# A change to a kernel

A Trainium2 kernel in Tile. Each change is traced through the code before it is run; then its result is given, and at the end why.

## The inputs

From the reference program:

~~~python
D_MODEL = 1024
BATCH = 1
SEQ = 512
DEPTH = 1
GRID_W = 64
CTX_LEN = 256
ATTN_HEADS = 8
ATTN_KV_HEADS = 2
ATTN_GROUP = ATTN_HEADS // ATTN_KV_HEADS
ATTN_HEAD_DIM = 64
WINDOW = 128
ATTN_BLOCK = 128
ROPE_BASE = 10000.0
DN_HEADS = 4
DN_HEAD_DIM = 128
DN_CONV = 5
DN_CHUNK = 64
ATTN_Q_W = ATTN_HEADS * ATTN_HEAD_DIM
ATTN_KV_W = ATTN_KV_HEADS * ATTN_HEAD_DIM
DN_W = DN_HEADS * DN_HEAD_DIM
MIX_W = ATTN_Q_W + DN_W
D_IN = ATTN_Q_W + 2 * ATTN_KV_W + 4 * DN_W + 4 * DN_HEADS
IN_SPLITS = (ATTN_Q_W, ATTN_Q_W + ATTN_KV_W, ATTN_Q_W + 2 * ATTN_KV_W,
             ATTN_Q_W + 2 * ATTN_KV_W + 3 * DN_W, ATTN_Q_W + 2 * ATTN_KV_W + 4 * DN_W)
PEER_HEADS = 8
PEER_N_KEYS = 128
PEER_EXPERTS = PEER_N_KEYS ** 2
PEER_KEY_HALF = 128
PEER_TOPK = 16
PEER_BLOCK = 128
DEEPNORM_ALPHA = (2 * DEPTH) ** 0.25
DEEPNORM_BETA = (8 * DEPTH) ** -0.25
LN_EPS = 1e-6
NEG_INF = -1e30
kernel_name = "hybrid_swa_gdn_peer_dit_layer"
_drawn_inputs = setup_inputs
def setup_inputs(seed: int = 0) -> dict:
    key = jax.random.key(seed)
    ks = jax.random.split(key, 22)
    d = D_MODEL
    def nrm(k, shape, s):
        return jax.random.normal(k, shape, jnp.float32) * s
    dt = jnp.exp(jax.random.uniform(ks[9], (DEPTH, 2, DN_HEADS), jnp.float32,
                                    minval=math.log(1e-3), maxval=math.log(1e-1)))
    return {
        "x": nrm(ks[0], (BATCH, SEQ, d), 1.0),
        "c": nrm(ks[1], (BATCH, d), 1.0),
        "ctx": nrm(ks[2], (BATCH, CTX_LEN, d), 1.0),
        "c_ctx": nrm(ks[3], (d,), 1.0),
        "w_ada": nrm(ks[4], (DEPTH, d, 6 * d), d ** -0.5),
        "b_ada": nrm(ks[5], (DEPTH, 6 * d), 0.02),
        "w_in": nrm(ks[6], (DEPTH, d, D_IN), d ** -0.5),
        "conv_w": nrm(ks[7], (DEPTH, DN_CONV, 3 * DN_W), DN_CONV ** -0.5),
        "a_log": jnp.log(jax.random.uniform(ks[8], (DEPTH, 2, DN_HEADS), jnp.float32,
                                            minval=1.0, maxval=16.0)),
        "dt_bias": dt + jnp.log(-jnp.expm1(-dt)),
        "sink": nrm(ks[10], (DEPTH, ATTN_HEADS), 0.5),
        "dn_norm_w": 1.0 + nrm(ks[11], (DEPTH, DN_HEAD_DIM), 0.02),
        "w_out": nrm(ks[12], (DEPTH, MIX_W, d), MIX_W ** -0.5 * DEEPNORM_BETA),
        "ln1_g": 1.0 + nrm(ks[13], (DEPTH, d), 0.02),
        "ln1_b": nrm(ks[14], (DEPTH, d), 0.02),
        "peer_wq": nrm(ks[15], (DEPTH, d, PEER_HEADS * 2 * PEER_KEY_HALF), d ** -0.5),
        "peer_sub_keys": nrm(ks[16], (DEPTH, 2, PEER_N_KEYS, PEER_KEY_HALF), PEER_KEY_HALF ** -0.5),
        "peer_u": nrm(ks[17], (DEPTH, PEER_EXPERTS, d), d ** -0.5),
        "peer_v": nrm(ks[18], (DEPTH, PEER_EXPERTS, d), DEEPNORM_BETA),
        "ln2_g": 1.0 + nrm(ks[19], (DEPTH, d), 0.02),
        "ln2_b": nrm(ks[20], (DEPTH, d), 0.02),
    }
def setup_inputs(seed=0):
    import zlib
    import numpy as np
    out = dict(_drawn_inputs(seed))
    spreads = {}
    factors = {'sink': 8.0, 'dn_norm_w': 4.209, 'ln2_g': 2.84, 'ln2_b': 2.949}
    for name, (base, spread) in spreads.items():
        noise = np.random.default_rng([zlib.crc32(name.encode()), seed]).standard_normal(out[name].shape)
        drawn = base * np.exp(spread * noise) if base else spread * noise
        out[name] = jnp.asarray(drawn.astype(out[name].dtype))
    for name, factor in factors.items():
        out[name] = (out[name] * factor).astype(out[name].dtype)
    return out
~~~

## The kernel

This version passes the check below. Parts that the changes do not touch are left out, as marked.

~~~python
import numpy as np
import concourse.bass as bass
import concourse.tile as tile
from concourse import mybir
import concourse._compat as _compat
def _warn_once_fixed(msg, *args, **kwargs):
    kwargs.pop("level", None)
_compat.warn_once_per_call_stack = _warn_once_fixed
_compat.log.warn_once_per_call_stack = _warn_once_fixed
F32 = mybir.dt.float32
F16 = mybir.dt.float16
BF16 = mybir.dt.bfloat16
I32 = mybir.dt.int32
U32 = mybir.dt.uint32
AF = mybir.ActivationFunctionType
OP = mybir.AluOpType
AX = mybir.AxisListType
D = 1024
T = 512
TC = 256
TA = T + TC
KT = D // 128
ALPHA = 2.0 ** 0.25
EPS = 1e-6
NEG = -1e30
WS = 64.0
PASS = ((0, 0), (0, 1), (1, 0))
C_IDENT, C_TRI, C_NGC, C_NGS, C_RPERM, C_ONES, C_BAND = 0, 1, 3, 5, 7, 8, 9
NC128 = 11
KB = 256
class Ev:
    def __init__(self):
        self.t = None
class Res:
    def __init__(self, items=()):
        self.q = [(0.0, n, i) for n, i in enumerate(items)]
        self.n = len(self.q)
    def give(self, t, item):
        self.n += 1
        self.q.append((t, self.n, item))
        self.q.sort(key=lambda e: e[:2])
class _Task:
    __slots__ = ("gen", "prio", "ready", "join", "pend", "pe")
    def __init__(self, gen, prio, ready):
        self.gen, self.prio, self.ready, self.join, self.pend = gen, prio, ready, 0.0, None
        self.pe = -1.0
class Driver:
    def __init__(self):
        self.free = dict.fromkeys(("PE", "DVE", "ACT", "POOL", "DMA"), 0.0)
        self.ready, self.blocked = [], []
    def add(self, gen, prio=0.0, at=0.0):
        t = _Task(gen, prio, at)
        self._advance(t, None)
# ... lines 54 to 60 left out
        _, res, n = p
# ... lines 62 to 126 left out
def get(res, n=1):
    return ("get", res, n)
def put(res, *items):
    return ("put", res) + items
def p16(n, m=1):
    return ("PE", m * max(0.027, n / 2400.0 + 0.0025))
def p32(n, m=1):
    return ("PE", m * max(0.107 * X["f32"], n * 0.429 * X["f32"] / 512))
def ptr32(m):
    return ("PE", 0.109 * m)
def dv(n, p=0, x=1):
    return ("DVE", 0.068 + n * 1.042e-3 / x + 0.062 * p)
def ac(n, p=0, sb=0):
    return ("ACT", 0.051 + 0.042 * sb + n * 0.833e-3 + 0.093 * p)
def pl(n):
    return ("POOL", 0.1 + 2.2e-3 * n)
def dm(nbytes):
    return ("DMA", nbytes / 360e3)
def later(step):
    return step + ("a",)
X = {'ch': 6.003, 'gt': 9.96, 'ka': 8.11, 'qa': 6.094, 'z': 11.34, 'ad2': 9.268, 'wo': 14.584, 'a1': 5.91, 'a2': 9.456, 'a0': 11.162, 'a3': 12.86, 'o1': 11.964, 'o2': 11.022, 'o0': 14.074, 'o3': 13.159, 'p00': 3.837, 'p01': 4.65, 'p10': 3.269, 'p11': 4.66, 'p20': 2.311, 'p21': 3.974, 'p30': 4.68, 'p31': 5.696, 'p40': 3.96, 'p41': 9.258, 'p50': 8.615, 'p51': 6.158, 'vg': 4.405, 'ga': 4.19, 'k': 5.652, 'v': 3.161, 'q': 5.8, 'cs': 6, 'ro': 6.055, 'vi': 3.515, 'hx': 3.581, 'lPE': 0.19, 'lDVE': 0.184, 'lACT': 0.18, 'lPOOL': 0.13, 'lDMA': 2.0, 'win': 0.177, 'f32': 2.175}
def layer(tc, io, dbg=None):
    nc = tc.nc
    V, A, G, PE = nc.vector, nc.scalar, nc.gpsimd, nc.tensor
# ... lines 151 to 153 left out
    def mm(out, l, r, start, stop):
        PE.matmul(out, lhsT=l, rhs=r, start=start, stop=stop, skip_group_check=True)
    apool = tc.tile_pool(name="arena", bufs=1)
    ppool = tc.tile_pool(name="psum", bufs=1, space=bass.MemoryType.PSUM)
    dpool = tc.tile_pool(name="scratch", bufs=1, space=bass.MemoryType.DRAM)
    with apool as ap_, ppool as pp_, dpool as dp_, tc.manual_schedule():
        _body(tc, nc, V, A, G, PE, io, dbg, drv, sync, mm, ap_, pp_, dp_)
def _body(tc, nc, V, A, G, PE, io, dbg, drv, sync, mm, ap_, pp_, dp_):
    ARENA = int(207.5 * KB)
    arena = ap_.tile([128, ARENA], F32, name="arena")
    banks = [pp_.tile([128, 512], F32, name=f"bank{i}") for i in range(8)]
    modrow = dp_.tile([4, D], F32, name="modrow")
    def reg(kb, shape, dt=F32):
        n = int(np.prod(shape))
        o = int(round(kb * KB))
        words = n if dt != F16 and dt != BF16 else (n + 1) // 2
        assert o + words <= ARENA, (kb, shape)
        a = arena[:, o:o + words]
        if dt != F32:
            a = a.bitcast(dt)
        if len(shape) == 1:
            return a
        names = "abcd"[:len(shape)]
        return a.rearrange(f"p ({' '.join(names)}) -> p {' '.join(names)}",
                           **{c: s for c, s in zip(names[1:], shape[1:])})
    class Bump:
        def __init__(self, kb, end):
            self.o, self.end = kb, end
        def __call__(self, shape, dt=F32):
            r = reg(self.o, shape, dt)
            w = int(np.prod(shape)) * (2 if dt in (F16, BF16) else 4)
            self.o += ((w + 31) // 32 * 32) / 1024.0
            assert self.o <= self.end + 1e-9, (self.o, self.end)
            return r
    def bk(b, shape, dt=F32):
        a = b if dt == F32 else b.bitcast(dt)
        n = int(np.prod(shape))
        a = a[:, 0:n]
        if len(shape) == 1:
            return a
        names = "abc"[:len(shape)]
        return a.rearrange(f"p ({' '.join(names)}) -> p {' '.join(names)}",
                           **{c: s for c, s in zip(names[1:], shape[1:])})
    def bc(ap, *shape):
        return ap.to_broadcast([128] + list(shape))
    def b4(ap):
        return ap[:, None, :].to_broadcast([128, 4, 128])
    def dump(name, ap):
        if name in dbg:
            sync.dma_start(dbg[name], ap)
    C = Bump(0, 17)
    cst = C([NC128, 128])
    m16 = C([15, 128], F16)
    cc = C([KT, 2])
    sT = C([KT, 2])
    modT = C([16, 2])
    c1024 = C([128])
    identb = C([128], BF16)
# ... lines 212 to 223 left out
    sm4 = Res([C([64]) for _ in range(2)])
    ident = cst[:, C_IDENT]
    ident16 = m16[:, 14]
    tri = [cst[:, C_TRI + d] for d in range(2)]
    ngc = [cst[:, C_NGC + d] for d in range(2)]
    ngs = [cst[:, C_NGS + d] for d in range(2)]
    B = Bump(17, 69)
    khT = B([4, TA])
    qhT = B([4, T])
    ktd, vtd = [dp_.tile([6, 128, 4, 128], F32, name=n) for n in ("ktd", "vtd")]
    zsd = dp_.tile([4, 128, T], F32, name="zsd")
    B = Bump(69, 101)
    qhl = [B([4, T], F16) for _ in range(2)]
    kzhl = [[B([TA], F16) for _ in range(2)] for _ in range(2)]
    vahl = [B([6, 128], F16) for _ in range(2)]
    Pslots = Res([B([640]) for _ in range(2)])
    PTslots = Res([B([2, 5, 128], F16) for _ in range(2)])
    oa_ = B([8, 64])
    B = Bump(69, 101)
    w0 = B([KT, 144])
    w0h = [B([KT, 144], F16) for _ in range(2)]
    mod1 = B([2048])
    bA = B([2048])
    hfs = Res([reg(49 + 2 * i, [512]) for i in range(10)])
    hhl = [reg(101, [KT, TA], F16), reg(113, [KT, TA], F16)]
    mix = [[reg(101 + 4 * t + 2 * j, [KT, 128], F16) for j in range(2)] for t in range(4)]
    o_acc = reg(61, [4, 4, 128])
    wst = Res([reg(125 + 4 * i, [KT, 128]) for i in range(2)])
    whl = Res([(reg(133 + 4 * i, [KT, 128], F16), reg(135 + 4 * i, [KT, 128], F16)) for i in range(2)])
    raws = Res([reg(141 + 3.125 * i, [774]) for i in range(2)])
    accs = Res([reg(147.25 + 3.125 * i, [770]) for i in range(2)])
    Sbuf = [[reg(178.5 + 2 * (2 * d + i), [4, 128]) for i in range(2)] for d in range(2)]
    rbuf = [[reg(kb + 2 * d, [4, 128]) for kb in (186.5, 145.5)] for d in range(2)]
    rsl = [Res([]), Res([])]
    vbuf = [reg(190.5 + 2 * d, [4, 128]) for d in range(2)]
    gtb = reg(143, [4, 128])
    oscr = reg(145, [128])
    x_sb = reg(154.5, [4, D])
    ctx_sb = reg(170.5, [2, D])
    adas = [reg(178.5 + 8 * i, [4, 512]) for i in range(3)]
    ada_first = Res(adas + [reg(17 + 8 * i, [4, 512]) for i in range(3)])
    ada = Res([])
    adacc = [[reg(kb, [512]), reg(90, [512])] for kb in (202.5, 37)]
    adab = Res([reg(92, [512])])
    cs = reg(86, [2, T])
    def unit(*kbs):
        return [reg(kb, [4, 128]) for kb in kbs]
    def solve_slot(kb, ky, kz):
        return dict(a16=reg(kb, [4, 128], F16), p=reg(kb + 1, [4, 128], F16), y=reg(ky, [4, 128], F16),
                    z=reg(kz, [4, 128], F16), z32=reg(kb, [4, 128]))
    units = Res([])
    units_early = [unit(*[kb + 2 * i for i in range(5)]) for kb in (154.5, 164.5)]
    units_ada, units_late = unit(*[194.5 + 2 * i for i in range(5)]), unit(*[125 + 2 * i for i in range(5)])
    solves = Res([])
    solves_early = solve_slot(174.5, 176.5, 177.5)
    solves_ada = solve_slot(204.5, 206.5, 100)
    units_mid, solves_mid = unit(*[39 + 2 * i for i in range(5)]), solve_slot(49, 51, 52)
    solves_late = [solve_slot(kb, kb + 2, kb + 3) for kb in (135, 139)]
    pj = tr = gp4 = at3 = Res(banks[0:7])
    obk = Res(banks[7:8])
    def rsqrt(v, r, a):
        n = v.shape[-1]
        yield dv(n)
        V.tensor_scalar(r.bitcast(U32), v.bitcast(U32), 1, None, op0=OP.logical_shift_right)
        yield dv(n)
        V.tensor_scalar(r.bitcast(I32), r.bitcast(I32), -1.0, float(0x5F3759DF), op0=OP.mult, op1=OP.add)
        for _ in range(3):
# ... lines 291 to 296 left out
    def bnhalf(w, src, i):
        V.bn_stats(w[:, 6 * i:6 * i + 6], src[:, i * 512:(i + 1) * 512])
# ... lines 299 to 303 left out
        V.tensor_scalar(v, v, EPS, None, op0=OP.add)
        yield dv(1)
        V.tensor_scalar(r.bitcast(U32), v.bitcast(U32), 1, None, op0=OP.logical_shift_right)
# ... lines 307 to 311 left out
        for _ in range(3):
# ... lines 313 to 316 left out
    def stats(src):
        w = yield get(sm)
        for i in range(2):
            yield later(dv(512))
            bnhalf(w, src, i)
        yield ("join",)
        yield from moments(w)
        return w
    def fetch(dst, src, nbytes, to, key, ev):
        yield dm(128 * nbytes)
        sync.dma_start(dst, src)
        to[key] = dst
        yield ("set", ev)
    ev_c0, ev_c1 = Ev(), Ev()
    ev_mod, ev_xn = Ev(), [Ev() for _ in range(6)]
    ev_xs = [Ev() for _ in range(6)]
    ev_rstd = Ev()
    ev_hT = Ev()
    rst6 = C([6])
    tmp6 = C([6])
    def t_const0():
        yield dm(8000)
        sync.dma_start(cc, io["cc"])
        yield dm(8192)
        sync.dma_start(bA[0:2], io["b_ada"][None, 0:2048].to_broadcast([2, 2048]))
        yield ac(16)
        A.activation(sT, cc, AF.Silu)
        yield ("set", ev_c0)
    def t_pads():
        for _, _, r in list(raws.q):
            for o in (0, 514, 772):
                yield pl(2)
                G.memset(r[:, o:o + 2], 0.0)
    def t_const1():
        yield dm(128 * 512)
        sync.dma_start(ident, io["cst"][:, C_IDENT])
        yield ("set", ev_c1)
    ev_c2 = Ev()
    def t_const2():
        yield dm(128 * (NC128 - 1) * 512)
        sync.dma_start(cst[:, 1:NC128], io["cst"][:, 1:NC128])
        yield dm(128 * 15 * 256)
        sync.dma_start(m16, io["m16"])
        yield dm(128 * 240)
        sync.dma_start(convw, io["convw"])
        for i, n in enumerate(("a_log", "dt_bias", "sink")):
            yield dm(4096)
            sync.dma_start(gpar[:, i], io[n][None, :].to_broadcast([128, 8]))
        yield dm(512)
        sync.dma_start(dnw, io["dnw"])
        yield pl(128)
        G.tensor_scalar(c1024, ident, 1024.0, None, op0=OP.mult)
        yield pl(128)
        G.tensor_copy(identb, ident)
        yield pl(256)
        G.tensor_copy(bandb[:, 0:2], cst[:, C_BAND:C_BAND + 2])
        yield pl(128)
        G.tensor_scalar(bandb[:, 2], ident, NEG, None, op0=OP.mult)
        yield pl(8)
        G.tensor_scalar(nsink, gpar[:, 2], -1.0, None, op0=OP.mult)
        yield ("set", ev_c2)
    xn = [x_sb[:, t] if t < 4 else ctx_sb[:, t - 4] for t in range(6)]
    def t_x(t):
# ... lines 380 to 397 left out
            V.tensor_scalar(xn[t], xn[t], mean6[:, t:t + 1], rst6[:, t:t + 1], op0=OP.subtract, op1=OP.mult)
        else:
            yield ac(D, 2, 1)
            A.activation(xn[t], xn[t], AF.Identity, scale=rst6[:, t:t + 1], bias=nmr6[:, t:t + 1])
        yield ("set", ev_xn[t])
    def t_rstd():
        for t in range(6):
            yield ev_xs[t]
        yield from rsqrt(var6, rst6, tmp6)
        yield dv(6)
        V.scalar_tensor_tensor(nmr6, mean6, -1.0, rst6, op0=OP.mult, op1=OP.mult)
        yield ("set", ev_rstd)
    def ada_load(ct, hf, slot):
        yield dm(128 * 8192)
        sync.dma_start(slot, io["w_ada"][ct, :, hf * 4:hf * 4 + 4])
    def t_ada1():
        evs = {}
        def load(ct, hf):
            s = yield get(ada_first)
            yield from ada_load(ct, hf, s)
            evs[ct, hf][1] = s
            yield ("set", evs[ct, hf][0])
        def turn(ct, b, ev):
            yield dv(512)
            V.tensor_tensor(mod1[0:2, ct * 512:(ct + 1) * 512], b[0:2], bA[0:2, ct * 512:(ct + 1) * 512], op=OP.add)
            yield put(pj, b)
            yield ev_c1
            yield ptr32(4)
            for i in range(ct * 4, ct * 4 + 4):
                PE.transpose(mps[:, i], mod1[0:2, i * 128:(i + 1) * 128], ident[0:2, 0:2])
            yield ("set", ev)
        left = []
        for ct in range(4):
            for hf in range(2):
                evs[ct, hf] = [Ev(), None]
        for ct in range(4):
            for hf in range(2):
                yield ("spawn", load(ct, hf), 1 + 0.01 * (ct * 2 + hf))
        yield ev_c0
        mb = yield get(obk)
        mps = bk(mb, [16, 2])
        for ct in range(4):
            b = yield get(pj)
            ps = bk(b, [512])
            for hf in range(2):
                yield evs[ct, hf][0]
                w = evs[ct, hf][1]
                yield p32(512, 4)
                for k in range(4):
                    mm(ps[0:2], sT[:, hf * 4 + k], w[:, k], hf + k == 0, hf + k == 4)
                yield put(ada_first, w)
            ev = Ev()
            yield ("spawn", turn(ct, b, ev), 1)
            left.append(ev)
        for ev in left:
            yield ev
        yield later(dv(16))
        V.tensor_copy(modT[:, 0:8], mps[:, 0:8])
        yield dv(16)
        V.tensor_scalar(modT[:, 8:16], mps[:, 8:16], 1.0, None, op0=OP.add)
        yield ("join",)
        yield put(obk, mb)
        for w in adas:
            yield put(ada, w)
        yield ("set", ev_mod)
    ev_ada2 = Ev()
    AD2 = X["ad2"]
    def t_ada2():
        yield ev_hT
        yield ev_c2
        evs = {}
        def load(ct, hf):
            s = yield get(ada)
            yield from ada_load(4 + ct, hf, s)
            evs[ct, hf][1] = s
            yield ("set", evs[ct, hf][0])
        for ct in range(8):
            for hf in range(2):
                evs[ct, hf] = [Ev(), None]
                yield ("spawn", load(ct, hf), AD2 + 0.01 * (ct * 2 + hf))
        evr = [Ev() for _ in range(8)]
        def row(ct, acc, ev):
            bias = yield get(adab)
            yield dm(2048)
            sync.dma_start(bias[0:1], io["b_ada"][None, 2048 + ct * 512:2048 + (ct + 1) * 512])
            b = yield get(obk)
            yield p32(512)
            mm(b[0:1], cst[:, C_ONES, 0:1], acc, True, True)
            yield dv(512)
            V.tensor_tensor(acc[0:1], b[0:1], bias[0:1], op=OP.add)
            yield put(obk, b)
            yield put(adab, bias)
            yield dm(2048)
            sync.dma_start(modrow[ct // 2, (ct % 2) * 512:(ct % 2 + 1) * 512][None, :], acc[0:1])
            yield ("set", ev)
        for ct in range(8):
            if ct > 1:
                yield evr[ct - 2]
            acc = adacc[ct % 2]
            for hf in range(2):
                yield evs[ct, hf][0]
                w = evs[ct, hf][1]
                for k in range(4):
                    s = sT[:, hf * 4 + k, 0:1]
                    if k % 2:
                        dst = w[:, k] if hf + k > 1 else acc[1]
                        yield ac(512, 1, 1)
                        A.activation(dst, w[:, k], AF.Copy, scale=s)
                        if hf + k > 1:
                            yield later(pl(512))
                            G.tensor_tensor(acc[1], acc[1], w[:, k], op=OP.add)
                    else:
                        yield later(dv(512, 1))
                        if hf + k == 0:
                            V.tensor_scalar(acc[0], w[:, k], s, None, op0=OP.mult)
                        else:
                            V.scalar_tensor_tensor(acc[0], w[:, k], s, acc[0], op0=OP.mult, op1=OP.add)
                yield ("join",)
                yield put(ada, w)
            yield pl(512)
            G.tensor_tensor(acc[0], acc[0], acc[1], op=OP.add)
            yield ("spawn", row(ct, acc[0], evr[ct]), 1)
        for ev in evr:
            yield ev
        yield ("set", ev_ada2)
        yield put(units, units_ada)
        yield ev_va
        yield put(solves, solves_ada)
    hT_left = [16]
    acc_early = reg(94, [770])
    ev_hk = [[Ev(), Ev()] for _ in range(KT)]
    def t_hT(k, lat):
        tiles = range(4) if lat else range(4, 6)
        o, n, j = (0, T, 0) if lat else (T, TC, 1)
        for t in tiles:
            yield ev_xn[t]
        b = yield get(pj)
        yield ptr32(n // 128)
        for i, t in enumerate(tiles):
            PE.transpose(b[:, i * 128:(i + 1) * 128], xn[t][:, k * 128:(k + 1) * 128], ident)
        yield ev_mod
        hf = yield get(hfs)
        yield later(ac(n, 2))
        A.activation(hhl[0][:, k, o:o + n], b[:, :n], AF.Identity, scale=modT[:, 8 + k, j:j + 1], bias=modT[:, k, j:j + 1])
        if k % 2 and not lat:
            yield later(ac(n, 2))
            A.activation(hf[:, :n], b[:, :n], AF.Identity, scale=modT[:, 8 + k, j:j + 1], bias=modT[:, k, j:j + 1])
        else:
            yield later(dv(n, 2))
            V.tensor_scalar(hf[:, :n], b[:, :n], modT[:, 8 + k, j:j + 1], modT[:, k, j:j + 1], op0=OP.mult, op1=OP.add)
        yield ("join",)
        yield put(pj, b)
        if k % 2:
            yield pl(n)
            G.tensor_tensor(hhl[1][:, k, o:o + n], hf[:, :n], hhl[0][:, k, o:o + n], op=OP.subtract)
        else:
# ... lines 554 to 558 left out
        if hT_left[0] == 0:
# ... lines 560 to 564 left out
            for o in (0, 514, 772):
                yield later(pl(2))
                G.memset(r3[:, o:o + 2], 0.0)
            yield ("join",)
            yield put(raws, r3)
            yield put(accs, reg(56.125, [770]))
    NW, NWF = 21, 2
    evD, evW, Wt, Wst = [Ev() for _ in range(NW)], [Ev() for _ in range(NW)], {}, {}
    ev_w0 = Ev()
    def t_w0():
        yield dm(128 * KT * 144 * 4)
        sync.dma_start(w0, io["w_in0"])
        yield ac(KT * 144, 0, 1)
        A.activation(w0h[0], w0, AF.Copy, scale=WS)
        yield dv(KT * 144)
        V.scalar_tensor_tensor(w0h[1], w0, WS, w0h[0], op0=OP.mult, op1=OP.subtract)
        yield ("set", ev_w0)
    def t_wdma(tis):
        if tis[0]:
            yield evD[tis[0] - 1]
        for ti in tis:
            s = yield get(wst)
            yield ("spawn", fetch(s, io["w_int"][ti], 4096, Wst, ti, evD[ti]), 1.5 if ti < NWF else 4)
    def t_wsplit(tis):
        for ti in tis:
            yield evD[ti]
            hl = yield get(whl)
            s = Wst[ti]
            yield ac(1024, 0, 1)
            A.activation(hl[0], s, AF.Copy, scale=WS)
            yield dv(1024)
            V.scalar_tensor_tensor(hl[1], s, WS, hl[0], op0=OP.mult, op1=OP.subtract)
            yield put(wst, s)
            Wt[ti] = hl
            yield ("set", evW[ti])
    ev_gb = Ev()
    def t_vg():
        yield ev_w0
        yield ev_hT
        for t in range(6):
            b = yield get(pj)
            ps = bk(b, [144])
            for k0 in range(0, KT, 4):
# ... lines 608 to 612 left out
            yield later(ac(128))
            A.activation(vahl_f[:, t], ps[:, 0:128], AF.Copy, scale=1.0 / WS)
            yield dv(16)
            V.tensor_scalar(gb[:, t], ps[:, 128:144], 1.0 / WS, None, op0=OP.mult)
            yield ("join",)
            yield put(pj, b)
        yield ("set", ev_gb)
        yield ev_mod
        yield later(ac(768, 0, 1))
        A.activation(vahl[0], vahl_f, AF.Copy)
        yield ("join",)
        yield pl(768)
        G.tensor_tensor(vahl[1], vahl_f, vahl[0], op=OP.subtract)
        yield ("set", ev_va)
# ... lines 627 to 643 left out
        A.activation(u2, u2, AF.Ln, bias=1.0)
        yield dv(96)
        V.scalar_tensor_tensor(u2, u, 0.0, u2, op0=OP.max, op1=OP.add)
# ... lines 647 to 661 left out
        V.tensor_scalar(ngam.rearrange(fl, d=2), gps[:, 0:2], -1.0, None, op0=OP.mult)
        yield later(ac(48))
        A.activation(egt.rearrange(fl, d=2), gps[:, 2:4], AF.Exp)
        yield dv(48)
        V.tensor_tensor(kds.rearrange(fl, d=2), gps[:, 2:4], ngam.rearrange(fl, d=2), op=OP.add)
# ... lines 667 to 669 left out
        V.tensor_tensor(nbg, ngam, lb, op=OP.add)
# ... lines 671 to 678 left out
        ps = b[:, :n]
# ... lines 680 to 695 left out
    ev_kd = [Ev() for _ in range(4)]
    def store(dst, acc, n, ev):
        yield dm(128 * 512 * n)
        sync.dma_start(dst, acc[:, 0:128 * n].rearrange("p (a b) -> p a b", a=n))
        yield put(accs, acc)
        yield ("set", ev)
    ev_lat = [Ev() for _ in range(12)]
    def evac(dst, b, n, ev, bank):
        yield ac(n)
        A.activation(dst, b[:, :n], AF.Copy, scale=1.0 / WS)
        yield put(bank, b)
        yield ("set", ev)
# ... lines 708 to 713 left out
        bank = obk if ti == 0 else pj
# ... lines 715 to 732 left out
        acc = yield get(accs)
# ... lines 734 to 801 left out
    def t_cs():
        yield ev_mod
        yield dm(128 * 4096)
        sync.dma_start(cs, io["cossin"])
        yield ("set", ev_cs)
    ev_kz = Ev()
    ev_qa = [Ev() for _ in range(4)]
    def rope(raw, b2):
        yield ("PE", 0.858)
        mm(b2, cst[:, C_RPERM], raw, True, True)
        t2 = yield get(raws)
        yield dv(T)
        V.tensor_tensor(t2[:, 0:T], b2, cs[:, 1], op=OP.mult)
        yield pl(T)
        G.tensor_tensor(raw, raw, cs[:, 0], op=OP.mult)
        yield dv(T)
        V.tensor_tensor(raw, raw, t2[:, 0:T], op=OP.add)
        yield put(raws, t2)
# ... lines 820 to 825 left out
        acc = yield get(accs)
# ... lines 827 to 858 left out
        acc = yield get(accs)
# ... lines 860 to 886 left out
        acc = yield get(accs)
# ... lines 888 to 892 left out
    def t_att0():
        for ev in [ev_ada2, ev_conv, ev_kz, ev_va, ev_c2] + ev_qa:
            yield ev
        held = yield get(accs, 3)
        yield put(accs, *[a for a in held if a is not acc_early])
        yield ("set", ev_att0)
# ... lines 899 to 916 left out
        for res, item, ev in ((units, units_mid, ev_um), (solves, solves_mid, ev_sm)):
# ... lines 918 to 936 left out
        at, keb, kd, pt, qe = un
# ... lines 938 to 943 left out
        def mask(i, last):
            mm(g1, identb, bandb[:, None, i].to_broadcast([128, 4, 128]), False, last)
# ... lines 946 to 967 left out
        V.tensor_tensor(at, at, kk, op=OP.mult)
        yield put(gp4, b2)
        yield pl(512)
        G.tensor_tensor(at, at, b4(ident), op=OP.add)
# ... lines 972 to 1067 left out
    def t_vin(d):
        yield ev_ada2
        for h in range(4):
            yield ev_v[h]
        yield put(rsl[d], rbuf[d][0])
        for s in range(6):
            r = yield get(rsl[d])
            yield ("spawn", fetch(r, vtd[order[d][s]], 2048, vin, (s, d), ev_vin[s, d]), 4)
    def t_chain(d):
        yield ev_ada2
        S = None
        for s in range(6):
# ... lines 1080 to 1149 left out
            S = Sn
        yield ("set", ev_chain[d])
    gsl = Res([gtb])
    def put_mix(k0, c, src):
        hi, lo = mix[c]
        yield ac(512)
        A.activation(hi[:, k0:k0 + 4], src, AF.Copy)
        yield dv(512)
        V.tensor_tensor(lo[:, k0:k0 + 4], src, hi[:, k0:k0 + 4], op=OP.subtract)
# ... lines 1159 to 1172 left out
        on = o_acc[:, c]
# ... lines 1174 to 1177 left out
        ps = bk(b, [4, 128])
# ... lines 1179 to 1182 left out
        V.scalar_tensor_tensor(gt, ps, dnw, gt, op0=OP.mult, op1=OP.mult)
# ... lines 1184 to 1191 left out
    TORD = (1, 2, 0, 3)
    def t_attn(i):
# ... lines 1194 to 1197 left out
        lo = max(i - 1, 0)
# ... lines 1199 to 1210 left out
        left = [8]
# ... lines 1212 to 1215 left out
        def head(s, t):
# ... lines 1217 to 1246 left out
            P = yield get(Pslots)
# ... lines 1248 to 1264 left out
            PT = yield get(PTslots)
# ... lines 1266 to 1308 left out
        V.tensor_tensor(dd, dd, es, op=OP.add)
# ... lines 1310 to 1316 left out
        ps = bk(b, [4, 128])
# ... lines 1318 to 1331 left out
    rows = {n: reg(kb, [D]) for n, kb in (("gt1", 33), ("ln1_g", 125), ("ln1_b", 129), ("sc2", 17), ("sh2", 21))}
    xsl = Res([])
    h2hl = [reg(154.5 + 8 * j, [KT, T], F16) for j in range(2)]
    SLOT = {1: 0, 2: 1, 0: 2, 3: 3}
    TILE = {v: k for k, v in SLOT.items()}
    x1d = dp_.tile([T, D], F32, name="x1d")
    h2d = dp_.tile([T, D], F32, name="h2d")
    ev_wo, ev_rows, ev_khall = [Ev(), Ev()], Ev(), Ev()
    ev_h2 = [Ev() for _ in range(4)]
    def t_wo():
        yield ev_p1
        def load(g, hf, k0, ev):
            s = yield get(wost)
            yield dm(128 * 4096)
            sync.dma_start(s, io["w_out"][hf, :, 4 * g + k0:4 * g + k0 + 2])
            w = wo[g][hf]
            yield ac(1024, 0, 1)
            A.activation(w[0][:, k0:k0 + 2], s, AF.Copy, scale=WS)
            yield dv(1024)
            V.scalar_tensor_tensor(w[1][:, k0:k0 + 2], s, WS, w[0][:, k0:k0 + 2], op0=OP.mult, op1=OP.subtract)
            yield put(wost, s)
            yield ("set", ev)
# ... lines 1354 to 1369 left out
    def t_khall():
        for s in range(6):
            for d in range(2):
                yield ev_khu[s, d]
        yield ("set", ev_khall)
    def t_rows():
# ... lines 1376 to 1393 left out
        yield ("set", ev_rows)
    def affine(dst, src, tm, g, b, fast):
        w = yield from stats(src)
        mean, r = w[:, 12:13], w[:, 0:1]
# ... lines 1398 to 1425 left out
        for hf in range(2):
# ... lines 1427 to 1440 left out
        V.scalar_tensor_tensor(tm, x, ALPHA, tm, op0=OP.mult, op1=OP.add)
# ... lines 1442 to 1468 left out
    FAST = (1, 2)
# ... lines 1470 to 1472 left out
    XP = 1.005
# ... lines 1474 to 1524 left out
def _peer(nc, V, A, G, PE, io, dbg, drv, sync, mm, reg, bk, bc, Bump, gp4, at3, obk, h2hl, h2d, x1d, modrow, dp_,
          sm, cst, ident, TILE, ev_h2, ev_gdn, ev_attall, ev_odone, stats, bnhalf, moments, fetch):
    ND = 384
    NE = 128
    NCH = ND // 16
    US, GS = 64.0, 16.0
    GSLOT = 3
    wd = dp_.tile([NE // 8, 128, NCH, 8, 16], F32, name="wd")
# ... lines 1533 to 1542 left out
    def tkset(kb):
        Q = Bump(kb, kb + 12)
        e, f = Q([1024]), Q([640])
        return dict(pa=e[:, 0:640].bitcast(U32).rearrange("p (a h k) -> p a h k", a=5, h=8),
                    eq=e.bitcast(F16).rearrange("p (i k h) -> p i k h", i=16, k=16),
                    cand=f[:, 0:512].rearrange("p (h i) -> p h i", h=8),
                    pf=f.rearrange("p (a h k) -> p a h k", a=5, h=8),
                    best=Q([8, 16]), pos=Q([8, 16]).bitcast(U32), posf=Q([8, 16]), ab=Q([2, 8, 16]), ab16=Q([2, 16, 8], F16),
                    itf=Q([2, 16, 8], F16), ii=Q([3, 16, 8]))
# ... lines 1552 to 1571 left out
    acts = Res([])
    def actr(kb, n):
        return [reg(kb + 1.5 * i, [ND]) for i in range(n)]
    acts0 = actr(97, 2) + actr(148, 3) + actr(7, 3)
# ... lines 1576 to 1603 left out
    def t_qload():
        yield ev_mem0
        yield dm(128 * 1024)
        sync.dma_start(subk, io["subkT"])
        yield dm(8192)
        sync.dma_start(iota16, io["iota16"])
        for hx in range(16):
            s = yield get(qst)
            yield ("spawn", fetch(s, io["wq"][hx], 4096, Qd, hx, evQd[hx]), 18)
    def t_qsplit():
        for hx in range(16):
            yield evQd[hx]
            hl = yield get(qhl)
            yield ac(1024, 0, 1)
            A.activation(hl[0], Qd[hx], AF.Copy, scale=WS)
            yield dv(1024)
            V.scalar_tensor_tensor(hl[1], Qd[hx], WS, hl[0], op0=OP.mult, op1=OP.subtract)
            yield put(qst, Qd[hx])
            Qw[hx] = hl
            yield ("set", evQ[hx])
# ... lines 1624 to 1650 left out
        A.activation(q, bk(b, [2, 128]), AF.Copy, scale=1.0 / WS)
        yield put(wqb, b)
        b = yield get(wqb)
        ps = bk(b, [2, 128])
# ... lines 1655 to 1668 left out
        row, v, i = sc, stop[s][:, hx], itop[s][:, hx]
# ... lines 1670 to 1745 left out
        def hk(ap):
            return ap.rearrange("p h k -> p k h")
# ... lines 1748 to 1789 left out
    def t_gates(s):
# ... lines 1791 to 1796 left out
        ps = bk(b, [3, 128])
# ... lines 1798 to 1802 left out
        def twice(n):
            return bc(ps[:, n, :, None], 128, 2)
# ... lines 1805 to 1808 left out
        A.activation(pT[2], twice(2), AF.Copy, scale=1024.0)
        yield dv(256)
        V.scalar_tensor_tensor(pT[3], twice(2), 1024.0, pT[2], op0=OP.mult, op1=OP.subtract)
        yield ("join",)
        yield put(wvb, b)
        left = [8]
        done = Ev()
        def chunk(n):
            tk = slice(n * 16, n * 16 + 16)
            oh = yield get(ohs)
            def col(i):
                return bc(pT[i][:, tk, None], 16, 64, 2)
            keys = iota[:, None].to_broadcast([128, 16, 64, 2])
            def row(i, tok):
                return oh[i][:, tok].rearrange("p a b -> p (a b)")
            yield later(dv(2048, 0, 2))
# ... lines 1825 to 1884 left out
    def t_uload():
        yield ev_h2all
        for e in range(NE):
            s = yield get(ust)
            yield ("spawn", fetch(s, io["peer_ut"][e], 4096, Ud, e, evUd[e]), 74)
    def t_usplit():
        for e in range(NE):
            yield evUd[e]
            hl = yield get(uhl)
            yield ac(1024, 0, 1)
            A.activation(hl[0], Ud[e], AF.Copy, scale=US)
            yield dv(1024)
            V.scalar_tensor_tensor(hl[1], Ud[e], US, hl[0], op0=OP.mult, op1=OP.subtract)
            yield put(ust, Ud[e])
            Uw[e] = hl
            yield ("set", evU[e])
    actd = dp_.tile([NE, 128, ND], F32, name="actd")
    spill = Res([])
    spilled, ev_spill = [], [Ev() for _ in range(NE)]
    NSPILL = 20
# ... lines 1905 to 1923 left out
    def t_act(e, b):
        yield ac(ND)
        A.activation(Aw[e], b[:, 0:ND], AF.Gelu, scale=1.0 / US)
        yield put(ub, b)
        if e in spilled:
            yield dm(128 * 4 * ND)
            sync.dma_start(actd[e], Aw[e])
            yield put(spill, Aw[e])
            yield ("set", ev_spill[e])
        else:
            yield ("set", evA[e])
    def t_aload():
        yield ev_wall
        for e in spilled:
            yield ev_spill[e]
            a = yield get(acts)
            yield dm(128 * 4 * ND)
            sync.dma_start(a, actd[e])
            Aw[e] = a
            yield ("set", evA[e])
    vv = io["peer_v"].rearrange("(a b) d -> a b d", b=128)
    def t_vload():
        yield ev_wall
        for e in range(NE):
            s = yield get(vst)
            yield ("spawn", fetch(s, vv[:, e], 4096, Vd, e, evVd[e]), 73)
    def t_wread():
        yield ev_wall
        for w in range(NE // 8):
            s = yield get(wrs)
            yield ("spawn", fetch(s, wd[w], 12288, Wr, w, evWr[w]), 73)
    def t_vsplit():
        for e in range(NE):
            yield evVd[e]
            hl = yield get(vhl)
            yield ac(1024, 0, 1)
            A.activation(hl[0], Vd[e], AF.Copy)
            yield dv(1024)
            V.tensor_tensor(hl[1], Vd[e], hl[0], op=OP.subtract)
            yield put(vst, Vd[e])
            Vw[e] = hl
            yield ("set", evV[e])
# ... lines 1966 to 1993 left out
        def product(e, s, halves=(0, 1)):
            yield later(p16(512, 3 * len(halves)))
            for n, (i, j) in enumerate(PASS):
                for hf in halves:
                    mm(ybank[s, hf], Gw[e][i][:, s * 128:(s + 1) * 128], Vw[e][j][:, hf * 512:(hf + 1) * 512],
                       e == 0 and n == 0, e == NE - 1 and n == 2)
# ... lines 2000 to 2013 left out
    TAIL = 7
# ... lines 2015 to 2048 left out
    def t_gu(p, r):
        yield dm(128 * 4096)
        yield dv(1024, 1)
        V.scalar_tensor_tensor(scr, r, 1.0, h2g, op0=OP.mult, op1=OP.mult, accum_out=gact[:, p:p + 1])
        yield put(grow, r)
        gu_left[0] -= 1
        if gu_left[0] == 0:
            yield ac(128, 0, 1)
            A.activation(gact, gact, AF.Gelu)
            yield dv(128)
            V.tensor_tensor(gact, gact, ggate, op=OP.mult)
            yield ("set", ev_ga)
# ... lines 2061 to 2080 left out
    def t_frows():
        yield ev_gv
        yield dm(128 * 4096)
        sync.dma_start(frows["gt2"], modrow[3][None, :].to_broadcast([128, D]))
        for n in ("ln2_g", "ln2_b"):
            yield dm(128 * 4096)
            sync.dma_start(frows[n], io[n][None, :].to_broadcast([128, D]))
        yield ac(D, 0, 1)
        A.activation(frows["gt2"], frows["gt2"], AF.Copy, scale=1.0 / GS)
        yield ("set", ev_fr)
    def t_final(s):
# ... lines 2092 to 2098 left out
        yield ac(D, 0, 1)
        A.activation(x, x, AF.Copy, scale=ALPHA)
        w = yield get(sm)
        for hf in range(2):
            sl = slice(hf * 512, (hf + 1) * 512)
            if s == GSLOT:
                yield dv(512)
# ... lines 2106 to 2113 left out
            bnhalf(w, y, hf)
        yield from moments(w)
        for hf in range(2):
            sl = slice(hf * 512, (hf + 1) * 512)
            yield dv(512, 1)
            V.scalar_tensor_tensor(x[:, sl], y[:, sl], w[:, 12:13], frows["ln2_g"][:, sl], op0=OP.subtract, op1=OP.mult)
# ... lines 2120 to 2149 left out
def _constants():
    i = np.arange(128)
    r, c = i[:, None], i[None, :]
    f = np.float32
    cst = np.zeros((128, NC128, 128), f)
    cst[:, C_IDENT] = np.eye(128)
    cst[:, C_TRI] = c >= r
    cst[:, C_TRI + 1] = c <= r
    cst[:, C_NGC] = np.where(c >= r, 0, NEG)
    cst[:, C_NGC + 1] = np.where(c <= r, 0, NEG)
    cst[:, C_NGS] = np.where(c > r, 0, NEG)
    cst[:, C_NGS + 1] = np.where(c < r, 0, NEG)
    for m in range(128):
        if m % 32 < 16:
            cst[m + 16, C_RPERM, m] = -1.0
        else:
            cst[m - 16, C_RPERM, m] = 1.0
    cst[:, C_ONES] = 1.0
    cst[:, C_BAND] = np.where(c >= r, 0, NEG)
    cst[:, C_BAND + 1] = np.where(c <= r, 0, NEG)
    m16 = np.zeros((128, 15, 128), np.float16)
    for l in range(7):
# ... lines 2172 to 2182 left out
        ang = pos[(p % 64) // 32] * freqs[p % 16]
        cs[p, 0] = np.cos(ang)
        cs[p, 1] = np.sin(ang)
    iota = np.broadcast_to(np.arange(128, dtype=np.float16)[None, :], (128, 128))
    return {"cst": cst, "m16": m16, "cossin": cs, "iota": iota,
            "iota16": np.broadcast_to(np.arange(16, dtype=np.float16)[None, :, None, None], (128, 16, 16, 8))}
def _layout(inp):
    g = {k: np.asarray(v) for k, v in inp.items()}
    o = {}
    o["x"] = g["x"][0]
    o["ctx"] = g["ctx"][0]
    o["cc"] = np.stack([g["c"][0], g["c_ctx"]], -1).reshape(KT, 128, 2).transpose(1, 0, 2)
    o["w_ada"] = g["w_ada"][0].reshape(KT, 128, 12, 512).transpose(2, 1, 0, 3)
    o["b_ada"] = g["b_ada"][0]
    w = g["w_in"][0]
    w3 = w.reshape(KT, 128, -1).transpose(1, 0, 2)
    o["w_in0"] = np.concatenate([w3[:, :, 640:768], w3[:, :, 2816:2832]], -1)
    dn = 768
    cols = []
    for base in (dn + 512, dn + 1024, dn):
        cols += [np.arange(base + h * 128, base + (h + 1) * 128) for h in range(4)]
    cols.append(np.arange(512, 640))
    for t in range(4):
        cols.append(np.concatenate([np.arange(t * 64, t * 64 + 64), np.arange((t + 4) * 64, (t + 5) * 64)]))
    cols += [np.arange(dn + 1536 + h * 128, dn + 1536 + (h + 1) * 128) for h in range(4)]
    o["w_int"] = np.stack([w3[:, :, c] for c in cols])
    o["convw"] = g["conv_w"][0].reshape(5, 12, 128).transpose(2, 1, 0)
    o["a_log"] = g["a_log"][0].reshape(8)
    o["dt_bias"] = g["dt_bias"][0].reshape(8)
    o["sink"] = g["sink"][0]
    o["dnw"] = g["dn_norm_w"][0][:, None]
    o["w_out"] = g["w_out"][0].reshape(KT, 128, 2, 512).transpose(2, 1, 0, 3)
    for n in ("ln1_g", "ln1_b", "ln2_g", "ln2_b"):
        o[n] = g[n][0]
    o["wq"] = g["peer_wq"][0].reshape(KT, 128, 16, 128).transpose(2, 1, 0, 3)
    o["subkT"] = g["peer_sub_keys"][0].transpose(2, 0, 1)
    o["peer_u"] = g["peer_u"][0]
    o["peer_ut"] = o["peer_u"].reshape(128, 128, KT, 128).transpose(1, 3, 2, 0)
    o["peer_v"] = g["peer_v"][0]
    o.update(_constants())
    return {k: np.ascontiguousarray(v) for k, v in o.items()}
def kernel(**inputs):
    import concourse.bacc as bacc
    from concourse.bass_utils import run_bass_kernel_spmd
    nc = bacc.Bacc("TRN2", target_bir_lowering=False, num_devices=1)
    arrays, io = {}, {}
    for name, a in _layout(inputs).items():
        arrays[f"in_{name}"] = a
        io[name] = nc.dram_tensor(f"in_{name}", a.shape, mybir.dt.from_np(a.dtype), kind="ExternalInput").ap()
    io["out"] = nc.dram_tensor("out_x", (T, D), F32, kind="ExternalOutput").ap()
    with tile.TileContext(nc) as tc:
        layer(tc, io)
    r = run_bass_kernel_spmd(nc, [arrays], core_ids=[0])
    return r.results[0]["out_x"].reshape(1, T, D)
~~~

## The check

Each version is built for the chip and then run in the instruction-level simulator with its race detector on. The run must end, and the outputs must be finite and agree with the reference within bounds. A version can fail by a data race, a semaphore race, a deadlock, NaN or inf, wrong values, a read of memory that it has not written, or a refusal by the build. The simulator fills memory that was never written with NaN and refuses most reads of bytes that still belong to an earlier tile. Tile gives a tile its slot at its first write; tiles of one tag take their slots in the order in which the code first writes them, while other ready work may be reordered; a deadlock over slots is found when the kernel is built.

## Change 1, to the kernel above

~~~diff
--- before.py
+++ after.py
@@ -242,8 +242,8 @@
     B = Bump(69, 101)
     w0 = B([KT, 144])
     w0h = [B([KT, 144], F16) for _ in range(2)]
-    mod1 = B([2048])
-    bA = B([2048])
+    mod1 = B([512])
+    bA = B([512])
     hfs = Res([reg(49 + 2 * i, [512]) for i in range(10)])
     hhl = [reg(101, [KT, TA], F16), reg(113, [KT, TA], F16)]
     mix = [[reg(101 + 4 * t + 2 * j, [KT, 128], F16) for j in range(2)] for t in range(4)]
@@ -263,8 +263,9 @@
     adas = [reg(178.5 + 8 * i, [4, 512]) for i in range(3)]
     ada_first = Res(adas + [reg(17 + 8 * i, [4, 512]) for i in range(3)])
     ada = Res([])
-    adacc = [[reg(kb, [512]), reg(90, [512])] for kb in (202.5, 37)]
-    adab = Res([reg(92, [512])])
+    adacc = [reg(kb, [512]) for kb in (202.5, 37)]
+    adab = reg(92, [512])
+    sT32 = reg(204.5, [KT, 16, 2])
     cs = reg(86, [2, T])
     def unit(*kbs):
         return [reg(kb, [4, 128]) for kb in kbs]
@@ -338,9 +339,11 @@
         yield dm(8000)
         sync.dma_start(cc, io["cc"])
         yield dm(8192)
-        sync.dma_start(bA[0:2], io["b_ada"][None, 0:2048].to_broadcast([2, 2048]))
+        yield from ada_bias(bA, 0)
         yield ac(16)
         A.activation(sT, cc, AF.Silu)
+        yield ac(256, 0, 2)
+        A.activation(sT32, sT[:, :, None, :].to_broadcast([128, KT, 16, 2]), AF.Copy)
         yield ("set", ev_c0)
     def t_pads():
         for _, _, r in list(raws.q):
@@ -407,54 +410,45 @@
         yield dv(6)
         V.scalar_tensor_tensor(nmr6, mean6, -1.0, rst6, op0=OP.mult, op1=OP.mult)
         yield ("set", ev_rstd)
-    def ada_load(ct, hf, slot):
-        yield dm(128 * 8192)
-        sync.dma_start(slot, io["w_ada"][ct, :, hf * 4:hf * 4 + 4])
+    def ada_bias(dst, g):
+        for c in range(4):
+            lo = g * 2048 + c * 512
+            yield dm(65536)
+            sync.dma_start(dst[32 * c:32 * c + 32], io["b_ada"][None, lo:lo + 512].to_broadcast([32, 512]))
+    def ada_group(g, ring, prio, ps):
+        evs, ws = [Ev() for _ in range(KT)], {}
+        def load(k):
+            ws[k] = yield get(ring)
+            yield dm(128 * 8192)
+            sync.dma_start(ws[k], io["w_ada"][g, k])
+            yield ("set", evs[k])
+        for k in range(KT):
+            yield ("spawn", load(k), prio + 0.01 * k)
+        for k in range(KT):
+            yield evs[k]
+            yield p32(512)
+            for c in range(4):
+                mm(ps[32 * c:32 * c + 32], sT32[:, k].rearrange("p a b -> p (a b)"), ws[k][:, c], k == 0, k == KT - 1)
+            yield put(ring, ws[k])
     def t_ada1():
-        evs = {}
-        def load(ct, hf):
-            s = yield get(ada_first)
-            yield from ada_load(ct, hf, s)
-            evs[ct, hf][1] = s
-            yield ("set", evs[ct, hf][0])
-        def turn(ct, b, ev):
-            yield dv(512)
-            V.tensor_tensor(mod1[0:2, ct * 512:(ct + 1) * 512], b[0:2], bA[0:2, ct * 512:(ct + 1) * 512], op=OP.add)
-            yield put(pj, b)
-            yield ev_c1
-            yield ptr32(4)
-            for i in range(ct * 4, ct * 4 + 4):
-                PE.transpose(mps[:, i], mod1[0:2, i * 128:(i + 1) * 128], ident[0:2, 0:2])
-            yield ("set", ev)
-        left = []
-        for ct in range(4):
-            for hf in range(2):
-                evs[ct, hf] = [Ev(), None]
-        for ct in range(4):
-            for hf in range(2):
-                yield ("spawn", load(ct, hf), 1 + 0.01 * (ct * 2 + hf))
+        mb = yield get(obk)
+        mps = bk(mb, [4, 4, 2])
+        mT = modT.rearrange("p (c i) a -> p c i a", i=4)
+        b = yield get(pj)
         yield ev_c0
-        mb = yield get(obk)
-        mps = bk(mb, [16, 2])
-        for ct in range(4):
-            b = yield get(pj)
-            ps = bk(b, [512])
-            for hf in range(2):
-                yield evs[ct, hf][0]
-                w = evs[ct, hf][1]
-                yield p32(512, 4)
-                for k in range(4):
-                    mm(ps[0:2], sT[:, hf * 4 + k], w[:, k], hf + k == 0, hf + k == 4)
-                yield put(ada_first, w)
-            ev = Ev()
-            yield ("spawn", turn(ct, b, ev), 1)
-            left.append(ev)
-        for ev in left:
-            yield ev
+        yield from ada_group(0, ada_first, 1, b)
+        yield dv(512)
+        V.tensor_tensor(mod1, b, bA, op=OP.add)
+        yield put(pj, b)
+        yield ev_c1
+        sel = ident.rearrange("p (c a) -> p c a", a=32)[:, :, 0:2]
+        yield p32(8, 4)
+        for i in range(4):
+            mm(mps[:, i], mod1[:, i * 128:(i + 1) * 128], sel, True, True)
         yield later(dv(16))
-        V.tensor_copy(modT[:, 0:8], mps[:, 0:8])
+        V.tensor_copy(mT[:, 0:2], mps[:, :, 0:2].rearrange("p i c a -> p c i a"))
         yield dv(16)
-        V.tensor_scalar(modT[:, 8:16], mps[:, 8:16], 1.0, None, op0=OP.add)
+        V.tensor_scalar(mT[:, 2:4], mps[:, :, 2:4].rearrange("p i c a -> p c i a"), 1.0, None, op0=OP.add)
         yield ("join",)
         yield put(obk, mb)
         for w in adas:
@@ -465,60 +459,16 @@
     def t_ada2():
         yield ev_hT
         yield ev_c2
-        evs = {}
-        def load(ct, hf):
-            s = yield get(ada)
-            yield from ada_load(4 + ct, hf, s)
-            evs[ct, hf][1] = s
-            yield ("set", evs[ct, hf][0])
-        for ct in range(8):
-            for hf in range(2):
-                evs[ct, hf] = [Ev(), None]
-                yield ("spawn", load(ct, hf), AD2 + 0.01 * (ct * 2 + hf))
-        evr = [Ev() for _ in range(8)]
-        def row(ct, acc, ev):
-            bias = yield get(adab)
-            yield dm(2048)
-            sync.dma_start(bias[0:1], io["b_ada"][None, 2048 + ct * 512:2048 + (ct + 1) * 512])
+        for g in (1, 2):
             b = yield get(obk)
-            yield p32(512)
-            mm(b[0:1], cst[:, C_ONES, 0:1], acc, True, True)
+            yield from ada_bias(adab, g)
+            yield from ada_group(g, ada, AD2 + g, b)
+            acc = adacc[g - 1]
             yield dv(512)
-            V.tensor_tensor(acc[0:1], b[0:1], bias[0:1], op=OP.add)
+            V.tensor_tensor(acc, b, adab, op=OP.add)
             yield put(obk, b)
-            yield put(adab, bias)
-            yield dm(2048)
-            sync.dma_start(modrow[ct // 2, (ct % 2) * 512:(ct % 2 + 1) * 512][None, :], acc[0:1])
-            yield ("set", ev)
-        for ct in range(8):
-            if ct > 1:
-                yield evr[ct - 2]
-            acc = adacc[ct % 2]
-            for hf in range(2):
-                yield evs[ct, hf][0]
-                w = evs[ct, hf][1]
-                for k in range(4):
-                    s = sT[:, hf * 4 + k, 0:1]
-                    if k % 2:
-                        dst = w[:, k] if hf + k > 1 else acc[1]
-                        yield ac(512, 1, 1)
-                        A.activation(dst, w[:, k], AF.Copy, scale=s)
-                        if hf + k > 1:
-                            yield later(pl(512))
-                            G.tensor_tensor(acc[1], acc[1], w[:, k], op=OP.add)
-                    else:
-                        yield later(dv(512, 1))
-                        if hf + k == 0:
-                            V.tensor_scalar(acc[0], w[:, k], s, None, op0=OP.mult)
-                        else:
-                            V.scalar_tensor_tensor(acc[0], w[:, k], s, acc[0], op0=OP.mult, op1=OP.add)
-                yield ("join",)
-                yield put(ada, w)
-            yield pl(512)
-            G.tensor_tensor(acc[0], acc[0], acc[1], op=OP.add)
-            yield ("spawn", row(ct, acc[0], evr[ct]), 1)
-        for ev in evr:
-            yield ev
+            yield dm(8192)
+            sync.dma_start(modrow[2 * g - 2:2 * g].rearrange("a (b c) -> (a b) c", b=2), acc[0:128:32])
         yield ("set", ev_ada2)
         yield put(units, units_ada)
         yield ev_va
@@ -2192,7 +2142,7 @@
     o["x"] = g["x"][0]
     o["ctx"] = g["ctx"][0]
     o["cc"] = np.stack([g["c"][0], g["c_ctx"]], -1).reshape(KT, 128, 2).transpose(1, 0, 2)
-    o["w_ada"] = g["w_ada"][0].reshape(KT, 128, 12, 512).transpose(2, 1, 0, 3)
+    o["w_ada"] = g["w_ada"][0].reshape(KT, 128, 3, 4, 512).transpose(2, 0, 1, 3, 4)
     o["b_ada"] = g["b_ada"][0]
     w = g["w_in"][0]
     w3 = w.reshape(KT, 128, -1).transpose(1, 0, 2)
~~~

### Trace

**1. Hunks.**
- H1: `mod1`, `bA` shrink from [2048] to [512] in `Bump(69, 101)`.
- H2: `adacc` becomes one [512] region each at KB 202.5 and 37; `adab` a plain region at 92; new `sT32` [8,16,2] fp32 at 204.5.
- H3: `t_const0` loads `bA` through `ada_bias(bA, 0)`; a new ScalarE Copy fills `sT32`, costed `ac(256, 0, 2)`.
- H4: new `ada_bias` (four 32-partition broadcast DMAs), `ada_group` (8 loads, 32 matmuls into four quadrants of one bank), rewritten `t_ada1` (`sel` matmuls into `mps`, view `mT`).
- H5: `t_ada2` runs two groups on bank7 (`obk`), stores `acc[0:128:32]` to `modrow`; `row`, `evr` and the `adab` get/put go.
- H6: `w_ada` layout becomes [3, KT, 128, 4, 512].

**2. Addresses.** `w0`: 8·144·4 = 4608 B, KB 69–73.5. `w0h`: 2×2304 B, to 78. New `mod1` 78–80, `bA` 80–82; before, 78–86 and 86–94. Both lie inside the old `mod1`, so no new neighbour. `sT32`: 256 words = 1 KB, 204.5–205.5, under the arena end 207.5. `adas` end at 178.5+24 = 202.5; `adacc[0]` is 202.5–204.5. Disjoint from both.

**3. Who else owns 204.5–205.5 in the printed lines?** `solves_ada = solve_slot(204.5, 206.5, 100)`: `a16` covers exactly 204.5–205.5. It is handed out by `yield put(solves, solves_ada)`, after `("set", ev_ada2)` and `yield ev_va`, so after the last `ada_group` matmul is emitted. `units_ada` spans 194.5–204.5 and stops short. The arena is one tile whose accesses Tile tracks, so the overwrite waits on the PE reads.

**4. First write of `sT32`.** Source `sT[:, :, None, :].to_broadcast([128, KT, 16, 2])` has free dims 8, 16 (step 0), 2; the destination has the same shape. `sT` is written by the Silu just before, on the same engine; Tile orders that read-after-write. Column 2a+j of `sT32[:, k]` is `sT[:, k, j]`: even columns latent, odd columns context. `t_ada1` has `yield ev_c0` before `ada_group`; `t_ada2` follows `ev_hT`, which follows `ev_mod`. `ada_bias` is defined below `t_const0`, but the generator body runs only once added to the driver; those lines are left out.

**5. `ada_group` operands.** `io["w_ada"][g, k]` is [128, 4, 512], the shape of an `adas` slot; element (p, c, n) is row 128k+p, column 2048g+512c+n. Per matmul: lhsT [128, 32], rhs [128, 512], out [32, 512] fp32, one 2 KiB bank, starting at partition 0, 32, 64, 96. The Trainium skill, "TensorE: Matmul & The Clock Gate", allows column tiles at partitions 32j:32j+32 for starts 0/32/64/96, measures a 16-tile packing, and also carries a note that quadrant 3 has an unsupported bug in the xbus table. All four use row tile 0, so the row-tile bank rule is not triggered. Whether the builder accepts an fp32 output at partition 96 the printed lines do not show; this stays open.

**6. Accumulation flags.** Order: k=0: c=0..3 each `start=True`; k=1..6 neither; k=7 `stop`. Does c=1's start clear c=0's bits? The Trainium skill, "PSUM — Partial Sum Buffer", states that the zero region is the bank times the quadrants written, ⌈M/32⌉·32 partitions, and that groups in different quadrants are independent. M=32, so c=1 clears partitions 32–63 only. At k=4, c=2 adds onto partitions 64–95 whose bits k=0 set. The same page warns that fp8 DoubleRow and float32r force col_grp=0xf, yet silicon followed the written quadrants; operands here are plain F32. Each quadrant ends with the sum of 8 products.

**7. Ring traffic.** `ada_first` has 6 slots for 8 loads: k=0..5 take slots, k=6 and 7 wait for `put(ring, ws[0])`, `ws[1]`, which come after matmuls needing only `evs[0]`, `evs[1]`. `ada` has 3 slots: loads are spawned at `prio + 0.01*k`; if handed out in k order, k=3 waits on k=0's put, and so on to k=7. The old code spawned 16 loads over 3 slots by the same means; the grant order lives in `_try`/`run`, left out. `ws[k]` is set before `evs[k]`. At the end `adas` go to `ada` after all eight puts.

**8. `obk` holding.** `t_ada1` now takes `mb` at once and `b` from the 7-bank pool; it returns `mb` before `ev_mod`, needing only `ev_c0`, `ev_c1` and loads. `t_ada2` holds bank7 over a whole group, needing only `ada` slots and DMAs; `evac` with `ti == 0` can only be delayed. No cycle appears among printed lines.

**9. Bias add, group 0.** `bA[32c:32c+32]` = `b_ada[512c : 512c+512]`; all 128 partitions written by four disjoint DMAs. `V.tensor_tensor(mod1, b, bA)` has one PSUM input, one SBUF input; all 128×512 of `b` was written in step 6. `mod1[32c+r, n]` = mod_j[512c+n], j = r%2.

**10. `sel` matmuls.** `sel[p, c, a]` = `ident[p, 32c+a]`, a<2: moving [128, 4, 2], 8 columns. `mps[:, i]` is [128, 4, 2], columns 8i..8i+7. out[m, c, a] = `mod1[32c+a, 128i+m]` = mod_a[512c+128i+m]; multiplication by 0/1 over finite values. Four `True, True` matmuls in one bank: each start clears bits, not data, and nothing accumulates. `yield ev_c1` precedes the `ident` read.

**11. `modT` indices.** `mT[p, c, i, a]` = `modT[p, 4c+i, a]`. Old: `modT[p, x, j]` = mod_j[128x+p]. With x = 4c+i: 512c+128i+p. Equal. x=0: c0,i0; x=9: c2,i1, column 1152+p, gets +1; x=15: c3,i3, 1920+p. `mT[:, 0:2]` is x 0–7, `mT[:, 2:4]` x 8–15, matching the old split. Both views are 3 free dims, fp32 PSUM reads.

**12. `t_ada2`.** g=1: bias `lo` = 2048..3584; g=2: 4096..5632, ending at 6144. `modrow[0:2]` rearranged to four rows of 512: row c = `modrow[c//2]`, half c%2, from `acc` partitions 0, 32, 64, 96, each r=0, latent. Old ct=0..7 mapped column block 4+ct to `modrow[ct//2]`, half ct%2; ct = 4(g−1)+c agrees, ct=7 gives `modrow[3]` second half. The partition step of 32 sits in dim 0 of a DMA source; the Trainium skill, "DMA: Bandwidth & Descriptors", says the partition is taken from dim 0 and warns only for later dims. A stepped dim 0 it does not name; a builder risk remains.

**13. Removed waits.** `evr[ct-2]` guarded reuse of `acc`; each `acc` is now used once. The `adab` put guarded bias reuse: g=2's DMAs are emitted after g=1's `tensor_tensor`, and Tile adds the write-after-read wait. `ev_ada2` is set after both stores are emitted. `adacc[1]` (37–39, old `khT` tail region per `Bump(17, 69)`: `khT` 17–29, `qhT` 29–37) — corrected: 37 starts past `qhT`. It and `adab` (inside `cs`, 86–90? no: 92–94, past it) are used between `ev_hT` and `ev_ada2`, the old window.

**14. Weighing.** Values, flags, first writes and reuse trace out correctly. The riskiest new access is four accumulation groups in one bank, closed by `ps[32 * c:32 * c + 32]` with M=32. Open points are build-side: output at partition 96 in fp32, `acc[0:128:32]`, and a changed emission order in left-out tasks. None is shown to fail, so a pass is expected, with a refusal the likeliest alternative.

Verdict before the run: it passes the check (chance of passing: 62 in 100).

### Result

The version passed the check.

## Why change 1 passed

A near version failed with a data race:

~~~text
PsumBankConflict: PSUM bank conflict (core 0): PE WRITE(bank7_73) and the earlier PE WRITE(bank7_73) both use PSUM bank 7, partitions 0-31, and nothing orders them: the earlier instruction is PE instruction #60 and engine PE is only synchronized with PE instructions through #56. PSUM collision: two Tensor Engine matmuls from different row tiles (stationary operands at SBUF partitions 0 and 32, tiling mode 32x128) write the same PSUM bank quadrant (partitions 0-127 and 0-127) without ordering. The PE array runs different row tiles of one tiling mode concurrently; on trn2 this is NRT error 1004 (PSUM_COLLISION) at 4 or more fp32 columns per matmul and silently wrong sums at 1-2 columns.
[cut]
~~~

From that version to this one:

~~~diff
--- before.py
+++ after.py
@@ -433,5 +433,6 @@
     def t_ada1():
         mb = yield get(obk)
-        mps = bk(mb, [16, 2])
+        mps = bk(mb, [4, 4, 2])
+        mT = modT.rearrange("p (c i) a -> p c i a", i=4)
         b = yield get(pj)
         yield ev_c0
@@ -441,13 +442,12 @@
         yield put(pj, b)
         yield ev_c1
-        for c in range(4):
-            rows = slice(32 * c, 32 * c + 2)
-            yield ptr32(4)
-            for i in range(4):
-                PE.transpose(mps[:, c * 4 + i], mod1[rows, i * 128:(i + 1) * 128], ident[rows, rows])
+        sel = ident.rearrange("p (c a) -> p c a", a=32)[:, :, 0:2]
+        yield p32(8, 4)
+        for i in range(4):
+            mm(mps[:, i], mod1[:, i * 128:(i + 1) * 128], sel, True, True)
         yield later(dv(16))
-        V.tensor_copy(modT[:, 0:8], mps[:, 0:8])
+        V.tensor_copy(mT[:, 0:2], mps[:, :, 0:2].rearrange("p i c a -> p c i a"))
         yield dv(16)
-        V.tensor_scalar(modT[:, 8:16], mps[:, 8:16], 1.0, None, op0=OP.add)
+        V.tensor_scalar(mT[:, 2:4], mps[:, :, 2:4].rearrange("p i c a -> p c i a"), 1.0, None, op0=OP.add)
         yield ("join",)
         yield put(obk, mb)
~~~

The most fragile place was turning `mod1` into `mps` on bank 7. `ada_group` leaves the wanted rows in pairs that start at partitions 0, 32, 64 and 96.

The near version read them with `PE.transpose(mps[:, c * 4 + i], mod1[rows, ...], ident[rows, rows])`, where `rows = slice(32 * c, 32 * c + 2)`. Each c is a different row tile, and all write partitions 0-127 of one bank. The message names stationary operands at partitions 0 and 32, so the pair is likely a c=0 transpose (#60) and a c=1 transpose.

The message states the deciding rule: row tiles of one tiling mode run concurrently and may not write one bank quadrant unordered. The Trainium skill, "PSUM — Partial Sum Buffer", agrees, including silently wrong sums at 1-2 columns; these transposes write 2.

The passing line is `mm(mps[:, i], mod1[:, i * 128:(i + 1) * 128], sel, True, True)`. Both operands span all 128 partitions, so the four matmuls share one row tile, and `sel` picks rows 32c+a as columns of `ident`. The original kernel's transposes were safe because all read `mod1[0:2, ...]`, from partition 0.

In `ada_group`, the four groups differ in output quadrant and in the moving slice `ws[k][:, c]`; with M=32 and K=128 they all use the full rows, so no two are different row tiles.

The trace in hindsight. Steps 5, 6 and 10-12 decided it, and their flags and indices recount correctly. Step 5 tested the row-tile rule for `ada_group` only. Step 10 checked values and start flags of the `sel` matmuls but never asked the row-tile question, where the near version failed; step 14 named another access as riskiest. Steps 4, 7, 8 and 14 rested partly on left-out driver and task lines. The result settles, for build and simulator, the fp32 output at partition 96, the source `acc[0:128:32]` and the slot grant order. Both accesses on a chip: not run.

To carry over. When a change spreads data over partition quadrants and TensorE then reads them back, check the start partition and row count of the operands of every matmul or transpose writing one PSUM bank. Different row tiles of one tiling mode writing the same bank quadrant need ordering or separate banks or quadrants; full 128-partition operands stay in one row tile.
